# A change to a kernel

A Trainium2 kernel in raw Bass. Each change is traced through the code before it is run; then its result is given, and at the end why.

## The inputs

From the reference program:

~~~python
D_MODEL = 1024
BATCH = 1
SEQ = 512
DEPTH = 1
HEAD_DIM = 64
NSA_HEADS = 8
NSA_GROUPS = 2
NSA_HPG = NSA_HEADS // NSA_GROUPS
CMP_LEN = 32
CMP_STRIDE = 16
CMP_HIDDEN = 2 * HEAD_DIM
SLC_BLOCK = 64
SLC_TOPN = 8
WINDOW = 256
FORCE_BONUS = 1.0e4
DIFF_HEADS = 4
FOX_HEADS = 8
N_BRANCH = 3
BRANCH_WIDTH = 512
D_FF = 2816
CONV_W = 3
Q_BLOCK = 128
EPS = 1e-6
NEG = -1.0e30
NSA_Q = NSA_HEADS * HEAD_DIM
NSA_KV = 3 * 2 * NSA_GROUPS * HEAD_DIM
NSA_GATE = 3 * NSA_HEADS
DIFF_Q = DIFF_HEADS * 2 * HEAD_DIM
DIFF_K = DIFF_HEADS * 2 * HEAD_DIM
DIFF_V = DIFF_HEADS * 2 * HEAD_DIM
FOX_Q = FOX_HEADS * HEAD_DIM
FOX_K = FOX_HEADS * HEAD_DIM
FOX_V = FOX_HEADS * HEAD_DIM
FOX_F = FOX_HEADS
MERGE_G = N_BRANCH * D_MODEL
IN_SIZES = (NSA_Q, NSA_KV, NSA_GATE, DIFF_Q, DIFF_K, DIFF_V, FOX_Q, FOX_K, FOX_V, FOX_F, MERGE_G)
D_IN = NSA_Q + NSA_KV + NSA_GATE + DIFF_Q + DIFF_K + DIFF_V + FOX_Q + FOX_K + FOX_V + FOX_F + MERGE_G
kernel_name = "hybrid_nsa_diff_fox_convffn"
def setup_inputs(seed: int = 0) -> dict:
    key = jax.random.key(seed)
    ks = jax.random.split(key, 24)
    f32 = jnp.float32
    n = lambda k, shape, scale: (jax.random.normal(k, shape, f32) * scale)
    gain = lambda k, shape: 1.0 + 0.02 * jax.random.normal(k, shape, f32)
    L, hd = CMP_LEN, HEAD_DIM
    return {
        "x": jax.random.normal(ks[0], (BATCH, SEQ, D_MODEL), f32),
        "attn_norm_g": gain(ks[1], (DEPTH, D_MODEL)),
        "w_in": n(ks[2], (DEPTH, D_MODEL, D_IN), D_MODEL ** -0.5),
        "nsa_q_g": gain(ks[3], (DEPTH, hd)),
        "nsa_k_g": gain(ks[4], (DEPTH, 3, hd)),
        "cmp_pe": n(ks[5], (DEPTH, 2, L, hd), 0.02),
        "cmp_w1": n(ks[6], (DEPTH, 2, L * hd, CMP_HIDDEN), (L * hd) ** -0.5),
        "cmp_w2": n(ks[7], (DEPTH, 2, CMP_HIDDEN, hd), CMP_HIDDEN ** -0.5),
        "diff_q_g": gain(ks[8], (DEPTH, hd)),
        "diff_k_g": gain(ks[9], (DEPTH, hd)),
        "diff_lam": n(ks[10], (DEPTH, 4, hd), 0.1),
        "diff_subln_g": gain(ks[11], (DEPTH, 2 * hd)),
        "fox_q_g": gain(ks[12], (DEPTH, hd)),
        "fox_k_g": gain(ks[13], (DEPTH, hd)),
        "fox_b": jax.random.uniform(ks[14], (DEPTH, FOX_HEADS), f32, 1.0, 4.0),
        "w_br": n(ks[15], (DEPTH, N_BRANCH, BRANCH_WIDTH, D_MODEL), BRANCH_WIDTH ** -0.5),
        "w_o": n(ks[16], (DEPTH, D_MODEL, D_MODEL), D_MODEL ** -0.5),
        "ffn_norm_g": gain(ks[17], (DEPTH, D_MODEL)),
        "w_up": n(ks[18], (DEPTH, D_MODEL, 2 * D_FF), D_MODEL ** -0.5),
        "conv_w": n(ks[19], (DEPTH, CONV_W, D_FF), CONV_W ** -0.5),
        "conv_b": n(ks[20], (DEPTH, D_FF), 0.02),
        "w_down": n(ks[21], (DEPTH, D_FF, D_MODEL), D_FF ** -0.5),
    }
def setup_inputs(seed=0):
    import zlib
    import numpy as np
    out = dict(_drawn_inputs(seed))
    spreads = {}
    factors = {'attn_norm_g': 3.057,
     'nsa_q_g': 8.0,
     'nsa_k_g': 8.0,
     'cmp_pe': 8.0,
     'diff_q_g': 7.556,
     'diff_k_g': 6.541,
     'diff_subln_g': 6.041,
     'fox_q_g': 8.0,
     'fox_k_g': 8.0,
     'ffn_norm_g': 3.997,
     'conv_b': 5.638}
    for name, (base, spread) in spreads.items():
        noise = np.random.default_rng([zlib.crc32(name.encode()), seed]).standard_normal(out[name].shape)
        drawn = base * np.exp(spread * noise) if base else spread * noise
        out[name] = __import__('jax').numpy.asarray(drawn.astype(out[name].dtype))
    for name, factor in factors.items():
        out[name] = (out[name] * factor).astype(out[name].dtype)
    return out
~~~

## The kernel

This version passes the check below. Parts that the changes do not touch are left out, as marked.

~~~python
import concourse.bass as bass
from concourse import mybir
from contextlib import ExitStack
P = 128
S = 512
D = 1024
HD = 64
TT = S // P
KD = D // P
D_FF = 2816
NF = D_FF // P
NCMP = 31
# ... lines 13 to 18 left out
C_SUBLN = C_CONVB + NF
C_QG = C_SUBLN + 1
C_KG = C_QG + 3
# ... lines 22 to 24 left out
C_END = C_FOXB + 8
K_ID, K_D, K_W, K_M, K_DC, K_SEL, K_VALID, K_U = 0, 128, 640, 1152, 1280, 1408, 2432, 2433
K_END = 3329
NSA, DIFF, FOX = 0, 1, 2
# ... lines 29 to 31 left out
BLOCKS = [(NSA, PROJ[NSA][0])]
# ... lines 33 to 37 left out
BI = {n: i for i, n in enumerate(BLOCKS)}
# ... lines 39 to 52 left out
def span(u):
    kind, h, c, i = u
    s0 = max(0, i - 2) * P if kind == "win" else 0
    return s0, (i + 1) * P - s0
# ... lines 57 to 63 left out
def attention_events(m):
    U = len(units_of(m))
    per = U // TT
    t_lag, o_lag = (3, 4) if m == DIFF else (2, 3)
    at = {}
    def put(j, *event):
        at.setdefault(j, []).append(event)
# ... lines 71 to 76 left out
    def put_fill(j, f0, f1):
        put(j, "G", f0, f1)
        for f in range(f0, f1):
            if (f + 1) % (2 * GATE_STEPS) == 0:
                b = BI[(m, "gate0")] + f // (2 * GATE_STEPS) + 2
                for piece in range(4):
                    if m < FOX or b < BI[(m, "gate3")] + 2:
# ... lines 84 to 90 stand in the diff
        put(3, "OC", 0)
        for i in range(1, TT):
            put(per * i - 12, "SC", i)
# ... lines 94 to 107 left out
    for i in range(TT):
        last = per * (i + 1) - 1 + o_lag
        if m == DIFF:
            put(last, "SUB", i)
            put(last + 1, "SUN", i)
            if i < TT - 1:
# ... lines 114 to 120 stand in the diff
        out += [("G", FILL - tail, FILL - 8), ("OT", TT - 1), ("G", FILL - 8, FILL), ("W", BI[(m, "gate3")] + 2, None), ("WL", BI[(m, "gate3")] + 2, None)]
    else:
        out += [("P", 0, 0), ("P", 0, 1), ("OT", TT - 1), ("P", 1, 0), ("P", 1, 1)]
    return first + out
def build(nc, x, wblk, w1, w2, params, consts, out):
    f32, f32r = mybir.dt.float32, mybir.dt.float32r
    ACT, ALU, AX = mybir.ActivationFunctionType, mybir.AluOpType, mybir.AxisListType
    KB = 1024
    place, results = {}, [0] * 8
    def plan(key, bank):
        place[key] = (bank, results[bank])
        results[bank] += 1
    turn = 0
    def plan_t(key):
        nonlocal turn
        plan(key, 4 + turn % 2)
        turn += 1
    T_CHUNKS = {n: [0, 1] for n in ("nq0", "nq1", "slc", "win", "dq0", "dq1", "dk0", "dk1", "fq0", "fq1", "fk0", "fk1")}
# ... lines 139 to 145 stand in the diff
        for n, name in enumerate(PROJ[m]):
            if m == NSA or n > 0:
                plan_p(m, name)
            if n > 0:
                for c in T_CHUNKS.get(PROJ[m][n - 1], []):
# ... lines 151 to 158 stand in the diff
            if name == "slc":
                plan(("KCT",), 7)
                plan(("F",), 6)
        for e in EVENTS[m]:
# ... lines 163 to 167 left out
            elif e[0] == "G":
                for f in range(e[1], e[2]):
                    if f % GATE_STEPS == 0:
                        plan(("G", m, f // GATE_STEPS), f // GATE_STEPS % 2)
            elif e[0] == "A":
                plan_t(("A", m, e[1]))
# ... lines 174 to 180 stand in the diff
                plan(("OC", e[1], 0), 2)
                plan(("OC", e[1], 1), 3)
            elif e[0] == "OT":
# ... lines 184 to 191 left out
        for half in range(2):
# ... lines 193 to 206 left out
    with ExitStack() as ctx:
        base = -(-nc.sbuf_base // 64) * 64
        used = [0]
        def at(name, shape, dt, off):
            size = 4
            for s in shape[1:]:
                size *= s
            used[0] = max(used[0], off + size)
            return nc.alloc_sbuf_tensor_at(name, shape, dt, offset=base + off)
# ... lines 216 to 220 left out
        RX = 80 * KB
# ... lines 222 to 224 left out
        probT = at("probT", [P, 2, S], f32, RX + 12 * KB)
        bt = at("bt", [P, 2, S], f32, RX + 12 * KB)
        hid = at("hid", [P, TT, D], f32, RX)
# ... lines 228 to 243 stand in the diff
        merged = at("merged", [P, KD, S], f32, RA + 64 * KB)
        RM = RA + 64 * KB
        cx = at("cx", [P, 2, S], f32, RM)
        cpe = at("cpe", [P, 2, 16, 2, 32], f32, RM + 4 * KB)
        pc = at("pc", [P, 2, 2, 4, 32], f32, RM)
        pcT = at("pcT", [P, 2, P], f32, RM + 2 * KB)
        w2_sb = at("w2_sb", [P, 2, HD], f32, RM + 12 * KB)
# ... lines 251 to 258 stand in the diff
        slopeI = at("slopeI", [P, 8, P], f32r, RC)
        distD = at("distD", [P, S], f32r, RC + 4 * KB)
        distW = at("distW", [P, S], f32r, RC + 6 * KB)
# ... lines 262 to 276 left out
        RK = RC + 19 * KB
        ident = at("ident", [P, P], f32, RK)
        identr = at("identr", [P, P], f32r, RK + 512)
        par = at("par", [P, C_END], f32, RK + KB)
# ... lines 281 to 317 left out
        ps = [ctx.enter_context(nc.psum_tensor(f"ps{i}", [P, S], f32)) for i in range(8)]
        def sem(name):
            return ctx.enter_context(nc.semaphore(name))
        psum_full = [sem(f"psum_full{i}") for i in range(8)]
        psum_free = [sem(f"psum_free{i}") for i in range(8)]
# ... lines 323 to 339 left out
        hi_taken = sem("hi_taken")
# ... lines 341 to 357 left out
        merged_ready = sem("merged_ready")
        merged_hi, merged_lo = sem("merged_hi"), sem("merged_lo")
        out_ready, out_done = sem("out_ready"), sem("out_done")
        def free(eng, key):
            b, r = place[key]
            eng.wait_ge(psum_free[b], r + 1)
        def full(eng, key):
            b, r = place[key]
            eng.wait_ge(psum_full[b], r + 1)
# ... lines 367 to 376 left out
        def bank(key):
            return ps[place[key][0]]
# ... lines 379 to 387 left out
        hi_at = {k: n + 1 for n, k in enumerate(hi_order)}
        QK_CHUNK = {"nq0": 0, "nq1": 2, "slc": 4, "win": 6, "dq0": 0, "dq1": 2, "dk0": 4, "dk1": 6,
# ... lines 390 to 393 left out
        NORMS = [n for m, n in NORM_JOBS]
        rs_order = [("N", 0), "nq0", ("KC",), "nq1", "slc", "win", "dq0", "dq1", "dk0", "dk1"]
        rs_order += [("SUB", i) for i in range(TT)] + ["fq0", "fq1", "fk0", "fk1", ("N", 1)]
# ... lines 397 to 412 stand in the diff
            kind, h, c, i = u
            if kind == "slc":
                return h // 4 * 64, 64
# ... lines 416 to 422 left out
        def _(sp):
# ... lines 424 to 432 left out
            sp.dma_start(par[:, :], params).then_inc(par_in, 16)
# ... lines 434 to 455 left out
        def _(act):
# ... lines 457 to 477 left out
            def take_hi(key, dst, src, scale):
                full(act, key)
                nc.scalar.activation(dst, src, ACT.Copy, scale=scale).then_inc(hi_taken, 1)
            def inv_rms(dst, src, width):
                rows, n = src.shape[0], src.shape[1]
                link(nc.scalar.activation(lnv[0:rows, 0:n], src, ACT.Ln, scale=1.0 / width, bias=epsc[0:rows, :]))
                nc.scalar.activation(dst, lnv[0:rows, 0:n], ACT.Exp, scale=-0.5).then_inc(rstd_ready, 1)
            def post(m, name):
                if name in T_CHUNKS:
                    w = P if name in ("slc", "win") else 256
                    n = NORMS.index(name)
                    for half in range(2):
                        full(act, ("P", m, name, half))
                        src = bank(("P", m, name, half))[:, :].rearrange("p (t c) -> p t c", t=2)
# ... lines 492 to 498 left out
                elif name in ("dv0", "dv1", "fv0", "fv1"):
                    vc = 256 * int(name[2])
                    for half in range(2):
                        full(act, ("P", m, name, half))
                        b = place[("P", m, name, half)][0]
                        nc.scalar.activation(V[:, 2 * half:2 * half + 2, vc:vc + 256],
                                             ps[b][:, :].rearrange("p (t c) -> p t c", t=2), ACT.Copy).then_inc(psum_free[b], 1)
            def post_t(m, name):
                if name == "small":
                    act.wait_ge(const_ready, 1)
                    free(act, ("ST",))
                    nc.scalar.activation(gsm[:, :, :], smallt[:, :, 0:24], ACT.Exp, scale=-1.0).then_inc(small_a, 1)
                    act.wait_ge(small_v, 1)
                    link(nc.scalar.activation(lf1[:, :, :], logf[:, :, :], ACT.Abs))
                    link(nc.scalar.activation(lf1[:, :, :], lf1[:, :, :], ACT.Exp, scale=-1.0))
                    nc.scalar.activation(lf2[:, :, :], lf1[:, :, :], ACT.Ln, bias=1.0).then_inc(small_a, 1)
                    act.wait_ge(small_v, 3)
# ... lines 516 to 522 stand in the diff
                    b = place[("H", 0)][0]
                    nc.scalar.activation(chid[:, 0, 0:64], ps[b][:, 0:64], ACT.Gelu_apprx_tanh).then_inc(psum_free[b], 1)
                    full(act, ("H", 1))
                    b = place[("H", 1)][0]
# ... lines 527 to 529 left out
                    ins.then_inc(psum_free[b], 1)
                    nc.scalar.preload_act_table_set(LN_EXP)
                elif name == "nq1":
                    full(act, ("KC",))
                    nc.scalar.activation(ksq[:, :], bank(("KC",))[0:HD, 0:HD], ACT.Square).then_inc(ksq_ready, 1)
# ... lines 535 to 546 stand in the diff
            act.wait_ge(eps_set, 1)
            for t in range(TT):
                act.wait_ge(x_in[t], 16)
# ... lines 550 to 552 left out
                nc.scalar.activation(rstd[:, t:t + 1], lnv[:, t:t + 1], ACT.Exp, scale=-0.5).then_inc(rstd_ready, 1)
# ... lines 554 to 559 left out
            for m in (NSA, DIFF, FOX):
# ... lines 561 to 563 left out
                for n in range(1, len(PROJ[m])):
                    prev, name = PROJ[m][n - 1], PROJ[m][n]
                    if m == NSA or n > 1:
                        split(BI[(m, name)] + 1)
                        post(m, prev)
                    post_t(m, prev)
                    if m == NSA:
                        compression(name)
                post(m, PROJ[m][-1])
                for e in EVENTS[m]:
                    what, j = e[0], e[1] if len(e) > 1 else None
                    if what == "T":
                        post_t(m, PROJ[m][-1])
                    if what == "S":
                        s0, n = span(units[j])
                        b = place[("S", m, j)][0]
                        act.wait_ge(max_ready, unit_no(m, j) + 1)
                        nc.scalar.activation(prob[:, j % 4, 0:n], ps[b][:, 0:n], ACT.Exp, bias=nmx[:, j:j + 1],
                                             accum_out=lsum[:, j:j + 1]).then_inc(psum_free[b], 1)
                    elif what == "A" and pv_index(m, j) % 2 == 1:
                        s0, n = span(units[j])
                        b = place[("A", m, j)][0]
                        full(act, ("A", m, j))
                        nc.scalar.activation(probT[:, 1, 0:n], ps[b][:, 0:n], ACT.Copy).then_inc(psum_free[b], 1)
                    elif what == "G":
                        for f in range(e[1], e[2]):
                            if (f + 1) % GATE_STEPS == 0:
# ... lines 591 to 595 left out
                                nc.scalar.activation(gate[:, c, :], ps[b][:, :], ACT.Tanh, scale=0.5).then_inc(psum_free[b], 1)
# ... lines 597 to 615 left out
                    elif what == "OT":
                        b = place[("OT", m, j)][0]
                        full(act, ("OT", m, j))
                        nc.scalar.activation(oT_h[:, :, j * P:(j + 1) * P], ps[b][:, :].rearrange("p (k t) -> p k t", k=4), ACT.Copy,
                                             scale=par[:, C_SUBLN:C_SUBLN + 1] if m == DIFF else 1.0).then_inc(oT_hi, 1)
# ... lines 621 to 673 left out
        def _(dve):
# ... lines 675 to 683 left out
            def split(b, piece=None):
# ... lines 685 to 693 left out
                ins = nc.vector.tensor_tensor(wl[b % 2][:, cols], raw[b % 2][:, cols], wh[b % 2][:, cols].bitcast(f32), ALU.subtract)
# ... lines 695 to 698 left out
            def take_lo(key, dst, hi, src, scale):
                dve.wait_ge(hi_taken, hi_at[key])
                b = place[key][0]
                nc.vector.scalar_tensor_tensor(dst, src, scale, hi.bitcast(f32), ALU.mult, ALU.subtract).then_inc(psum_free[b], 1)
            def post(m, name):
                if name in T_CHUNKS:
# ... lines 705 to 716 left out
                    for half in range(2):
                        b = place[("P", m, name, half)][0]
                        src = ps[b][:, :].rearrange("p (t h c) -> p t h c", t=2, c=HD)[:, :, 0:nh, :]
                        r = rstd[:, 8 * half:8 * half + 8].rearrange("p (t h) -> p t h", t=2)[:, :, 0:nh].unsqueeze(3).to_broadcast([P, 2, nh, HD])
                        if kv:
                            dst = nrm[q % 2][:, 2 * half:2 * half + 2, :].rearrange("p t (g r c) -> p t g r c", g=2, r=2)
                            nc.vector.tensor_tensor(dst[:, :, :, 0, :], src, r, ALU.mult)
                            ins = nc.vector.tensor_tensor(dst[:, :, :, 1, :], src, r, ALU.mult)
                        else:
                            dst = nrm[q % 2][:, 2 * half:2 * half + 2, :].rearrange("p t (h c) -> p t h c", c=HD)
                            ins = nc.vector.tensor_tensor(dst, src, r, ALU.mult)
                        ins.then_inc(psum_free[b], 1)
                elif name == "cmp":
                    for kv in range(2):
# ... lines 731 to 741 left out
                        for g in range(2):
                            pairs = cx[:, g, :].rearrange("p (n r two) -> p two r n", r=8, two=2)[:, 0]
                            for r in range(2):
                                c0 = C_PE + 16 * kv + 8 * r
                                pe_ = par[:, c0:c0 + 8].unsqueeze(2).to_broadcast([P, 8, NCMP])
                                ins = nc.vector.tensor_tensor(cpe[:, kv, 8 * r:8 * r + 8, g, 0:NCMP], pairs[:, :, r:r + NCMP],
                                                              pe_, ALU.add)
                        ins.then_inc(cpe_ready, 1)
                elif name == "small":
                    full(dve, ("P", m, name, 0))
                    b = place[("P", m, name, 0)][0]
                    nc.vector.tensor_copy(smT[:, :], ps[b][0:32, :]).then_inc(psum_free[b], 1)
            def post_t(m, name):
                if name == "small":
# ... lines 756 to 758 left out
                    nc.vector.tensor_copy(smallt[:, :, :], ps[b][:, 0:P].rearrange("p (t c) -> p t c", t=TT)).then_inc(psum_free[b], 1)
                    free(dve, ("ST",))
                    fb = par[:, C_FOXB:C_FOXB + 8].unsqueeze(1).to_broadcast([P, TT, 8])
                    nc.vector.tensor_tensor(logf[:, :, :], smallt[:, :, 24:32], fb, ALU.add).then_inc(small_v, 1)
                    lv = par[:, C_LAM:C_LAM + 4 * HD].rearrange("p (a b c) -> p a b c", a=2, b=2)
                    nc.vector.tensor_tensor(lprod[:, :, :], lv[:, :, 0, :], lv[:, :, 1, :], ALU.mult).then_inc(small_v, 1)
                    dve.wait_ge(small_v, 2)
                    nc.vector.tensor_reduce(lamt[:, :], lprod[:, :, :], AX.X, ALU.add).then_inc(small_v, 1)
# ... lines 767 to 770 left out
                    link(nc.vector.tensor_scalar(lf1[:, :, :], logf[:, :, :], 0.0, None, ALU.min))
                    nc.vector.tensor_tensor(logf[:, :, :], lf1[:, :, :], lf2[:, :, :], ALU.subtract).then_inc(small_v, 1)
                    dve.wait_ge(small_a, 3)
# ... lines 774 to 781 stand in the diff
                    nc.vector.tensor_reduce(kss[:, :], ksq[:, :], AX.X, ALU.add).then_inc(kss_ready, 1)
                    link(nc.vector.memset(vblk[:, :, :], 0.0))
                    full(dve, ("VC",))
# ... lines 785 to 787 left out
                    ins.then_inc(psum_free[b], 1)
                    dve.wait_ge(rstd_ready, rs_at[("KC",)])
                    b = place[("KC",)][0]
# ... lines 791 to 803 stand in the diff
                                                   ALU.subtract).then_inc(psum_free[b], 1)
            nc.vector.memset(epsc[:, :], EPS).then_inc(eps_set, 1)
            for t in range(TT):
# ... lines 807 to 810 left out
                nc.vector.tensor_tensor(ss[:, t:t + 1], xss[:, t, 0:1], xss[:, t, 1:2], ALU.add).then_inc(x_sums, 1)
                dve.wait_ge(rstd_ready, t + 1)
                nc.vector.tensor_scalar(xn0[:, t, :], x0[:, t, :], rstd[:, t:t + 1], None, ALU.mult).then_inc(xn_ready, 1)
# ... lines 814 to 821 left out
            for m in (NSA, DIFF, FOX):
                units = units_of(m)
                for n in range(1, len(PROJ[m])):
                    prev, name = PROJ[m][n - 1], PROJ[m][n]
                    if m == NSA or n > 1:
                        split(BI[(m, name)] + 1)
                        post(m, prev)
                    post_t(m, prev)
                    if m == NSA:
                        compression(name)
                post(m, PROJ[m][-1])
                for e in EVENTS[m]:
                    what, j = e[0], e[1] if len(e) > 1 else None
                    if what == "T":
                        post_t(m, PROJ[m][-1])
                    if what in ("S", "C", "A", "O"):
                        kind, h, c, i = units[j]
                        s0, n = span(units[j])
                    if what == "S":
                        full(dve, ("S", m, j))
                        nc.vector.tensor_reduce(nmx[:, j:j + 1], bank(("S", m, j))[:, 0:n], AX.X, ALU.max, negate=True).then_inc(max_ready, 1)
                    elif what == "C":
                        free(dve, ("S", m, j))
                        if m == DIFF:
# ... lines 846 to 848 left out
                            dst = prob[:, 4 + (j // 2) % 2, 0:n]
                            link(nc.vector.tensor_scalar(dst, prob[:, (j - 1) % 4, 0:n], rl[:, j - 1:j], None, ALU.mult))
                            nc.vector.scalar_tensor_tensor(dst, prob[:, j % 4, 0:n], coef[:, j:j + 1], dst, ALU.mult, ALU.add).then_inc(comb_ready, 1)
# ... lines 852 to 856 left out
                    elif what == "A" and pv_index(m, j) % 2 == 0:
                        b = place[("A", m, j)][0]
                        full(dve, ("A", m, j))
                        nc.vector.tensor_copy(probT[:, 0, 0:n], ps[b][:, 0:n]).then_inc(psum_free[b], 1)
                    elif what == "O":
                        b = place[("O", m, j)][0]
                        full(dve, ("O", m, j))
                        dst = otok[:, i % 2, h * HD:(h + 1) * HD]
# ... lines 865 to 873 left out
                    elif what == "SC":
                        full(dve, ("SC", j))
                        b = place[("SC", j)][0]
                        src = ps[b][:, 0:256].rearrange("p (a e n) -> p e a n", a=4, e=2)
# ... lines 878 to 890 left out
                    elif what == "OC":
                        for k in range(2):
                            full(dve, ("OC", j, k))
                            b = place[("OC", j, k)][0]
                            dst = otok[:, j % 2, :].rearrange("p (a e c) -> p e a c", e=2, c=HD)[:, k]
                            nc.vector.tensor_copy(dst, ps[b][:, 0:256].rearrange("p (a c) -> p a c", a=4)).then_inc(psum_free[b], 1)
                    elif what == "SUB":
                        dve.wait_ge(sub_sq, j + 1)
                        nc.vector.tensor_reduce(hss[:, j, :], sq[:, 0, :].rearrange("p (h c) -> p h c", c=P), AX.X, ALU.add).then_inc(sub_sums, 1)
                    elif what == "SUN":
                        dve.wait_ge(rstd_ready, rs_at[("SUB", j)])
                        v = otok[:, j % 2, :].rearrange("p (h c) -> p h c", c=P)
                        nc.vector.tensor_tensor(v, v, rstd[:, 4 * j:4 * j + 4].unsqueeze(2).to_broadcast([P, 4, P]), ALU.mult).then_inc(sub_ready, 1)
                    elif what == "OT":
                        dve.wait_ge(oT_hi, TT * m + j + 1)
                        b = place[("OT", m, j)][0]
                        nc.vector.scalar_tensor_tensor(oT_l[:, :, j * P:(j + 1) * P], ps[b][:, :].rearrange("p (k t) -> p k t", k=4),
                                                       par[:, C_SUBLN:C_SUBLN + 1] if m == DIFF else 1.0,
                                                       oT_h[:, :, j * P:(j + 1) * P].bitcast(f32), ALU.mult, ALU.subtract).then_inc(psum_free[b], 1)
# ... lines 910 to 912 left out
                def merged_part(c):
                    dve.wait_ge(merged_hi, c + 1)
                    nc.vector.scalar_tensor_tensor(mT_l[:, c, :], merged[:, c, :], 0.5, mT_h[:, c, :].bitcast(f32), ALU.mult,
                                                   ALU.subtract).then_inc(merged_lo, 1)
                for c in range(KD):
                    free(dve, ("G", m, c))
# ... lines 919 to 933 stand in the diff
                        split(BI[(m, f"br{c // 4}")] + 2)
            def ffn_lo(k):
                take_lo(("N", 1, k), aT_l[:, k, :], aT_h[:, k, :], bank(("N", 1, k))[:, :], par[:, C_FFN + k:C_FFN + k + 1])
            nc.vector.memset(ones[:, :], 1.0).then_inc(diag_ready, 1)
            dve.wait_ge(h_in, 16)
            for n in range(4):
                for half in range(2):
                    full(dve, ("WO", n, half))
                    b = place[("WO", n, half)][0]
                    dst = hid[:, 2 * half:2 * half + 2, n * 256:(n + 1) * 256]
                    nc.vector.tensor_tensor(dst, ps[b][:, :].rearrange("p (t c) -> p t c", t=2), dst, ALU.add).then_inc(psum_free[b], 1)
# ... lines 945 to 951 left out
            nc.vector.tensor_reduce(ss[:, :], sst[:, :, :], AX.X, ALU.add).then_inc(sums_ready, 1)
            dve.wait_ge(rstd_ready, rs_at[("N", 1)])
            for t in range(TT):
                nc.vector.tensor_scalar(diag[:, t, :], ident[:, :], rstd[:, t:t + 1], None, ALU.mult).then_inc(diag_ready, 1)
            split(BI[("wo", 3)] + 2)
            full(dve, ("R",))
            nc.vector.tensor_copy(rstdT[:, :], bank(("R",))[:, :]).then_inc(psum_free[6], 1)
            free(dve, ("R",))
            with dve.Fori(0, N_UP) as i:
# ... lines 961 to 976 left out
                for c in range(2):
                    dve.wait_ge(psum_full[2 + c], i + (up0[2 + c] + 1))
                    dve.wait_ge(glr_ready, 2 * i + (c + 1))
                    nc.vector.tensor_tensor(av[:, c, :], gl[:, c, :], ps[2 + c][:, :], ALU.mult).then_inc(psum_free[2 + c], 1)
                for c in range(2):
                    dve.wait_ge(act_hi, 2 * i + (c + 1))
                    k = bass.ds(2 * i + c, 1)
                    nc.vector.tensor_tensor(actT_l[:, k, :].rearrange("p o n -> p (o n)"), av[:, c, :],
                                            actT_h[:, k, :].rearrange("p o n -> p (o n)").bitcast(f32), ALU.subtract).then_inc(act_lo, 1)
# ... lines 986 to 988 left out
            def finish(d):
                full(dve, ("YT", d))
                cols = slice(d * P, (d + 1) * P)
                nc.vector.tensor_tensor(outt[:, :, cols], bank(("YT", d))[:, :].rearrange("p (t c) -> p t c", t=TT), hid[:, :, cols],
                                        ALU.add).then_inc(out_ready, 1)
            for d in range(KD):
                if d % 2 == 1:
                    full(dve, ("Y", d))
                    b = place[("Y", d)][0]
                    nc.vector.tensor_copy(yT[:, d, :], ps[b][:, :]).then_inc(psum_free[b], 1)
                if d >= 2:
                    finish(d - 2)
            finish(KD - 2)
            finish(KD - 1)
# ... lines 1003 to 1008 stand in the diff
            nc.gpsimd.tensor_copy(distW[:, :], stage[:, K_W:K_W + S])
# ... lines 1010 to 1022 stand in the diff
                    pool.wait_ge(gelu_ready, 2 * i + (c + 1))
                    nc.gpsimd.tensor_tensor(gl[:, c, :], gl[:, c, :], rstdT[:, :], ALU.mult).then_inc(glr_ready, 1)
        @block.tensor
        def _(pe):
            def begin(key):
                b, r = place[key]
                if r:
                    pe.wait_ge(psum_free[b], r)
                return ps[b]
            def done(key, ins):
                ins.then_inc(psum_full[place[key][0]], 1)
            def passes(dst, a_h, a_l, b_h, b_l, start, stop):
                nc.tensor.matmul(dst, a_h, b_h, start=start, stop=False)
                nc.tensor.matmul(dst, a_h, b_l, start=False, stop=False)
                return nc.tensor.matmul(dst, a_l, b_h, start=False, stop=stop)
# ... lines 1038 to 1040 left out
            def project(b, keys, tiles=(0, 1)):
                h, l = weights(b, KD, 256)
                for key in keys:
                    half = key[3]
                    bk = begin(key) if 0 in tiles else bank(key)
                    for t in tiles:
                        rows = slice((2 * half + t) * P, (2 * half + t + 1) * P)
# ... lines 1048 to 1090 left out
                    done(("KCT",), nc.tensor.transpose(bk[:, 0:64], ktok[:, :, :].rearrange("n r c -> n (r c)"), ident[0:HD, 0:HD]))
# ... lines 1092 to 1104 left out
            for m in (NSA, DIFF, FOX):
                units = units_of(m)
                for n, name in enumerate(PROJ[m]):
# ... lines 1108 to 1131 left out
                    if m == NSA:
                        compression(name)
                def scores(j):
# ... lines 1135 to 1141 stand in the diff
                        nc.tensor.matmul(dst, sel[:, h, :], fT[:, 0:n], start=True, stop=False)
                        nc.tensor.matmul(bk[:, n - P:n], identr[:, :], causal[:, :], start=False, stop=False)
                    else:
                        dist = distW if kind == "win" else distD
                        sl = h if kind != "diff" else 2 * h + 1
# ... lines 1147 to 1154 stand in the diff
                    v0, vw = v_cols(u)
                    free(pe, ("A", m, q))
                    for name in PROJ[m]:
# ... lines 1158 to 1178 left out
                for e in EVENTS[m]:
# ... lines 1180 to 1191 left out
                    elif what == "A":
# ... lines 1193 to 1196 left out
                        s0, n = span(units[j])
# ... lines 1198 to 1201 left out
                    elif what == "SC":
                        rows = slice(j * P, (j + 1) * P)
                        if j == 0:
                            pe.wait_ge(const_ready, 1)
                            for name in ("nq0", "nq1"):
                                for c in range(2):
                                    free(pe, ("T", m, name, c))
                            for key in (("VC",), ("KCT",), ("F",)):
# ... lines 1210 to 1218 stand in the diff
                        transposes(("TC", j), [pc[:, j % 2, k].rearrange("p a n -> p (a n)") for k in range(2)])
                    elif what == "OC":
                        free(pe, ("TC", j))
                        for k in range(2):
                            bk = begin(("OC", j, k))
                            done(("OC", j, k), nc.tensor.matmul(bk[:, 0:256], pcT[:, k, :], vblk[:, :, :].rearrange("p a c -> p (a c)"),
                                                                start=True, stop=True))
# ... lines 1226 to 1250 left out
            for n in range(4):
# ... lines 1252 to 1255 left out
                for half, t, ks in steps:
                    key = ("WO", n, half)
                    bk = begin(key) if t == 0 and ks[0] == 0 else bank(key)
                    rows = slice((2 * half + t) * P, (2 * half + t + 1) * P)
                    for k in ks:
                        pe.wait_ge(merged_lo, k + 1)
                        ins = passes(bk[:, t * 256:(t + 1) * 256], mT_h[:, k, rows], mT_l[:, k, rows], h[:, k], l[:, k], k == 0, k == KD - 1)
                    if t == 1:
# ... lines 1264 to 1289 stand in the diff
            for t in range(TT):
                ins = nc.tensor.matmul(bk[:, t * P:(t + 1) * P], ones[:, :], diag[:, t, :], start=True, stop=True)
            done(("R",), ins)
# ... lines 1293 to 1328 left out
def pack_params(np, a):
# ... lines 1330 to 1335 left out
    rows = [np.broadcast_to(v.reshape(1, -1), (P, v.size)) for v in (a["diff_lam"][0], a["fox_b"][0])]
# ... lines 1337 to 1408 left out
~~~

## The check

Each version is built for the chip and then run in the instruction-level simulator with its race detector on. The run must end, and the outputs must be finite and agree with the reference within bounds. A version can fail by a data race, a semaphore race, a deadlock, NaN or inf, wrong values, a read of memory that it has not written, or a refusal by the build. The simulator fills memory that was never written with NaN and refuses most reads of bytes that still belong to an earlier tile. The race detector takes semaphore waits and drains, with what follows from them, as order. Queue order serves between TensorE's matmuls and transposes, except in the row-tile case below; on another engine it does not order a compute instruction's write after an earlier compute instruction's read, whatever the distance. It also counts as data races, when nothing orders them, two engines on one PSUM bank and 32-partition quadrant, reads included; two matmuls from different row tiles of one tiling mode into one bank and quadrant; and two Pool instructions in which different Q7 cores both read or both write the same 16 partitions, the cores being counted from each operand's start partition. A wait on an engine's compute instruction covers its earlier compute instructions. Most reads of SBUF or PSUM bytes last written under another tensor's name are refused, padding included.

## Change 1, to the kernel above

~~~diff
--- before.py
+++ after.py
@@ -84,7 +84,7 @@
                         put(j + 1 + piece, "W", b, piece)
                         put(j + 2 + piece, "WL", b, piece)
     if m == NSA:
-        put(-1, "SC", 0)
+        put(-2, "SC", 0)
         put(-1, "G", head, head + 8)
         put(1, "CN", 0)
         put(2, "TC", 0)
@@ -114,7 +114,7 @@
                 put(last + 3, "OT", i)
         elif i < TT - 1:
             put(last + 1, "OT", i)
-    order = {k: n for n, k in enumerate(("SC", "S", "C", "CN", "TC", "OC", "G", "A", "O", "SUB", "SUN", "OT", "WL", "W"))}
+    order = {k: n for n, k in enumerate(("S", "C", "CN", "TC", "OC", "G", "SC", "A", "O", "SUB", "SUN", "OT", "WL", "W"))}
     out = [e for j in sorted(at) for e in sorted(at[j], key=lambda e: order[e[0]])]
     first = [("G", 0, HEAD_FILL[m]), ("T",)]
     if m == FOX:
@@ -139,7 +139,7 @@
     EVENTS = {m: attention_events(m) for m in (NSA, DIFF, FOX)}
     def plan_p(m, name):
         for half in range(1 if name == "small" else 2):
-            plan(("P", m, name, half), (BI[(m, name)] % 2) * 2 + half)
+            plan(("P", m, name, half), 6 + half if name == "nq0" else (BI[(m, name)] % 2) * 2 + half)
     for k in range(KD):
         plan(("N", 0, k), k)
     for m in (NSA, DIFF, FOX):
@@ -151,8 +151,8 @@
                     plan_t(("T", m, PROJ[m][n - 1], c))
             if name == "nq0":
                 plan_t(("ST",))
-                plan(("H", 0), 6)
-                plan(("H", 1), 7)
+                plan(("H", 0), 0)
+                plan(("H", 1), 1)
             if name == "nq1":
                 plan(("KC",), 6)
                 plan(("VC",), 7)
@@ -174,7 +174,7 @@
             elif e[0] == "O":
                 plan(("O", m, e[1]), 2 + pv_index(m, e[1]) % 2)
             elif e[0] == "SC":
-                plan(("SC", e[1]), 6)
+                plan(("SC", e[1]), 7)
             elif e[0] == "TC":
                 plan_t(("TC", e[1]))
             elif e[0] == "OC":
@@ -228,16 +228,15 @@
         RA = 96 * KB
         stage = at("stage", [P, K_U], f32, RA)
         xn0 = at("xn0", [P, TT, D], f32, RA + 16 * KB)
-        q_h = at("q_h", [P, 4, S], f32r, RA)
-        q_l = at("q_l", [P, 4, S], f32r, RA + 8 * KB)
-        k_h = at("k_h", [P, 4, S], f32r, RA + 16 * KB)
-        k_l = at("k_l", [P, 4, S], f32r, RA + 24 * KB)
+        q_hl = at("q_hl", [P, 8, S], f32r, RA)
+        k_hh = at("k_hh", [P, 8, S], f32r, RA + 16 * KB)
+        k_l = at("k_l", [P, 4, S], f32r, RA + 32 * KB)
         oT_h = at("oT_h", [P, 4, S], f32r, RA)
         oT_l = at("oT_l", [P, 4, S], f32r, RA + 8 * KB)
         mT_h = at("mT_h", [P, KD, S], f32r, RA + 16 * KB)
         mT_l = at("mT_l", [P, KD, S], f32r, RA + 32 * KB)
-        V = at("V", [P, TT, S], f32, RA + 32 * KB)
-        biasC = at("biasC", [P, TT, 8, 32], f32r, RA + 40 * KB)
+        V = at("V", [P, TT, S], f32, RA + 40 * KB)
+        biasC = at("biasC", [P, TT, 8, 32], f32r, RA + 24 * KB)
         smT = at("smT", [32, S], f32, RX + 12 * KB)
         gate = at("gate", [P, KD, S], f32, RA + 48 * KB)
         w1_sb = at("w1_sb", [P, 2, 16, P], f32, RA + 48 * KB)
@@ -251,8 +250,8 @@
         chid = at("chid", [P, 2, P], f32, RM + 12 * KB + 512)
         ktok = at("ktok", [HD, 2, HD], f32, RM + 13 * KB + 512)
         ksq = at("ksq", [HD, HD], f32, RM + 11 * KB)
-        kc_h = at("kc_h", [P, 2, 2, 32], f32r, RM + 14 * KB)
-        kc_l = at("kc_l", [P, 2, 2, 32], f32r, RM + 14 * KB + 512)
+        kc_hh = at("kc_hh", [P, 2, 32], f32r, RM + 14 * KB)
+        kc_l = at("kc_l", [P, 2, 32], f32r, RM + 14 * KB + 256)
         vblk = at("vblk", [P, 4, HD], f32, RM + 15 * KB)
         sq = at("sq", [P, 2, S], f32, RA + 80 * KB)
         RC = RA + 84 * KB
@@ -397,16 +396,12 @@
         rs_at = {k: n + TT for n, k in enumerate(rs_order)}
         def operands(m, u):
             kind, h, c, i = u
-            s0, n = span(u)
             if kind in ("slc", "win"):
-                b, qc, kc = 64 * (h % 2), h // 2, (0 if kind == "slc" else 2) + h // 4
-            elif kind == "diff":
-                b, qc, kc = 64 * c, h, h
-            else:
-                b, qc, kc = 64 * (h % 2), h // 2, h // 2
-            return slice(b, b + 64), qc, kc
-        def head_rows(chunk):
-            return (q_h[:, chunk, :], q_l[:, chunk, :]) if chunk < 4 else (k_h[:, chunk - 4, :], k_l[:, chunk - 4, :])
+                kc = (0 if kind == "slc" else 2) + h // 4
+                return slice(64 * (h % 2), 64 * (h % 2) + 64), h, kc, kc
+            if kind == "diff":
+                h = 2 * h + c
+            return slice(64 * (h % 2), 64 * (h % 2) + 64), h, h, h // 2
         def unit_no(m, j):
             return sum(len(units_of(q)) for q in range(m)) + j
         def v_cols(u):
@@ -516,7 +511,22 @@
                     nc.scalar.activation(lame[:, :], lamt[:, :], ACT.Exp).then_inc(small_a, 1)
                 for c in T_CHUNKS.get(name, []):
                     g = GAIN[name]
-                    take_hi(("T", m, name, c), head_rows(QK_CHUNK[name] + c)[0], bank(("T", m, name, c))[:, :], par[:, g:g + 1])
+                    chunk = QK_CHUNK[name] + c
+                    key = ("T", m, name, c)
+                    if name in ("slc", "win"):
+                        take_hi(key, k_hh[:, chunk - 4, :], bank(key)[:, :], par[:, g:g + 1])
+                        continue
+                    full(act, key)
+                    for e in range(2):
+                        home = slice(64 * e, 64 * e + 64)
+                        src, gain = bank(key)[home, :], par[home, g:g + 1]
+                        if chunk < 4:
+                            ins = nc.scalar.activation(q_hl[home, 2 * chunk + e, :], src, ACT.Copy, scale=gain)
+                        else:
+                            for r in range(2):
+                                dst = k_hh[64 * r:64 * r + 64, 2 * (chunk - 4) + e, :]
+                                ins = nc.scalar.activation(dst, src, ACT.Copy, scale=gain)
+                    ins.then_inc(hi_taken, 1)
             def compression(name):
                 if name == "nq0":
                     full(act, ("H", 0))
@@ -535,12 +545,7 @@
                     act.wait_ge(kss_ready, 1)
                     inv_rms(rstd[0:HD, 0:1], kss[:, :], HD)
                 elif name == "slc":
-                    full(act, ("KCT",))
-                    for k in range(2):
-                        hd_ = slice(64 * k, 64 * k + 64)
-                        src = bank(("KCT",))[hd_, 0:64].rearrange("p (g n) -> p g n", g=2)
-                        ins = nc.scalar.activation(kc_h[hd_, :, k, :], src, ACT.Copy, scale=par[hd_, C_KG:C_KG + 1])
-                    ins.then_inc(hi_taken, 1)
+                    take_hi(("KCT",), kc_hh[:, :, :], bank(("KCT",))[:, 0:64].rearrange("p (g n) -> p g n", g=2), par[:, C_KG:C_KG + 1])
                     full(act, ("F",))
                     nc.scalar.activation(fT[0:8, :], bank(("F",))[0:8, :], ACT.Copy, scale=-1.0).then_inc(hi_taken, 1)
             nc.scalar.preload_act_table_set(LN_EXP)
@@ -774,8 +779,20 @@
                     link(nc.vector.scalar_tensor_tensor(neglam[:, :], lame[:, 1:2], -LAM_INIT, lame[:, 0:1], ALU.add, ALU.subtract))
                 for c in T_CHUNKS.get(name, []):
                     g = GAIN[name]
-                    hi, lo = head_rows(QK_CHUNK[name] + c)
-                    take_lo(("T", m, name, c), lo, hi, bank(("T", m, name, c))[:, :], par[:, g:g + 1])
+                    chunk = QK_CHUNK[name] + c
+                    key = ("T", m, name, c)
+                    if name in ("slc", "win"):
+                        take_lo(key, k_l[:, chunk - 4, :], k_hh[:, chunk - 4, :], bank(key)[:, :], par[:, g:g + 1])
+                        continue
+                    dve.wait_ge(hi_taken, hi_at[key])
+                    for e in range(2):
+                        home, other = slice(64 * e, 64 * e + 64), slice(64 - 64 * e, 128 - 64 * e)
+                        if chunk < 4:
+                            dst, hi = q_hl[other, 2 * chunk + e, :], q_hl[home, 2 * chunk + e, :]
+                        else:
+                            dst, hi = k_l[home, chunk - 4, :], k_hh[home, 2 * (chunk - 4) + e, :]
+                        ins = nc.vector.scalar_tensor_tensor(dst, bank(key)[home, :], par[home, g:g + 1], hi.bitcast(f32), ALU.mult, ALU.subtract)
+                    ins.then_inc(psum_free[place[key][0]], 1)
             def compression(name):
                 if name == "nq1":
                     dve.wait_ge(ksq_ready, 1)
@@ -791,13 +808,8 @@
                     nc.vector.tensor_scalar(ktok[:, 0, :], ps[b][0:HD, 0:HD], rstd[0:HD, 0:1], None, ALU.mult)
                     nc.vector.tensor_scalar(ktok[:, 1, :], ps[b][0:HD, 0:HD], rstd[0:HD, 0:1], None, ALU.mult).then_inc(psum_free[b], 1)
                 elif name == "slc":
-                    dve.wait_ge(hi_taken, hi_at[("KCT",)])
-                    for k in range(2):
-                        hd_ = slice(64 * k, 64 * k + 64)
-                        src = bank(("KCT",))[hd_, 0:64].rearrange("p (g n) -> p g n", g=2)
-                        ins = nc.vector.scalar_tensor_tensor(kc_l[hd_, :, k, :], src, par[hd_, C_KG:C_KG + 1], kc_h[hd_, :, k, :].bitcast(f32),
-                                                             ALU.mult, ALU.subtract)
-                    ins.then_inc(psum_free[place[("KCT",)][0]], 1)
+                    take_lo(("KCT",), kc_l[:, :, :], kc_hh[:, :, :], bank(("KCT",))[:, 0:64].rearrange("p (g n) -> p g n", g=2),
+                            par[:, C_KG:C_KG + 1])
                     dve.wait_ge(hi_taken, hi_at[("F",)])
                     b = place[("F",)][0]
                     nc.vector.scalar_tensor_tensor(fT[32:40, :], ps[b][0:8, :], -1.0, fT[0:8, :].bitcast(f32), ALU.mult,
@@ -919,15 +931,11 @@
                     full(dve, ("B", m, c))
                     pb = place[("B", m, c)][0]
                     dst = merged[:, c, :] if m == NSA else bt[:, c % 2, :]
+                    if m > NSA and c >= 2:
+                        dve.wait_ge(merged_ready, (m - 1) * KD + c - 1)
                     nc.vector.scalar_tensor_tensor(dst, gate[:, c, :], 1.0, ps[pb][:, :], ALU.add, ALU.mult).then_inc(psum_free[pb], 1)
                     if m == FOX and c > 0:
                         merged_part(c - 1)
-                    if m > NSA:
-                        free(dve, ("B", m, c))
-                        free(dve, ("B", NSA, c))
-                        if m == FOX:
-                            dve.wait_ge(merged_ready, c + 1)
-                        nc.vector.tensor_tensor(merged[:, c, :], merged[:, c, :], bt[:, c % 2, :], ALU.add).then_inc(merged_ready, 1)
                     if m == FOX and c == KD - 1:
                         merged_part(c)
                     if c % 4 == 3:
@@ -1003,6 +1011,7 @@
         @block.gpsimd
         def _(pool):
             pool.wait_ge(const_in, 32)
+            pool.wait_ge(psum_full[7], 1)
             nc.gpsimd.tensor_copy(valid[:, :], stage[:, K_VALID:K_VALID + 1])
             nc.gpsimd.tensor_copy(identr[:, :], stage[:, K_ID:K_ID + P])
             nc.gpsimd.tensor_copy(distD[:, :], stage[:, K_D:K_D + S])
@@ -1010,13 +1019,18 @@
             nc.gpsimd.tensor_copy(causal[:, :], stage[:, K_M:K_M + P])
             for h in range(8):
                 nc.gpsimd.tensor_scalar(biasC[:, :, h, :], stage[:, K_DC:K_DC + P].rearrange("p (t n) -> p t n", t=TT), SLOPES8[h], None, ALU.mult)
-            nc.gpsimd.memset(kc_h[:, :, :, :].bitcast(f32), 0.0)
-            nc.gpsimd.memset(kc_l[:, :, :, :].bitcast(f32), 0.0)
             nc.gpsimd.tensor_copy(sel[:, :, :].rearrange("p h n -> p (h n)"), stage[:, K_SEL:K_SEL + 1024])
             nc.gpsimd.memset(fT[:, :].bitcast(f32), 0.0)
             for h in range(8):
                 ins = nc.gpsimd.tensor_scalar(slopeI[:, h, :], stage[:, K_ID:K_ID + P], SLOPES8[h], None, ALU.mult)
             ins.then_inc(const_ready, 1)
+            for m in (DIFF, FOX):
+                for c in range(KD):
+                    free(pool, ("B", m, c))
+                    free(pool, ("B", NSA, c))
+                    if m == FOX:
+                        pool.wait_ge(merged_ready, c + 1)
+                    nc.gpsimd.tensor_tensor(merged[:, c, :], merged[:, c, :], bt[:, c % 2, :], ALU.add).then_inc(merged_ready, 1)
             pool.wait_ge(psum_free[6], place[("R",)][1] + 1)
             with pool.Fori(0, N_UP) as i:
                 for c in range(2):
@@ -1135,7 +1149,7 @@
                     u = units[j]
                     kind, h, c, i = u
                     s0, n = span(u)
-                    rows, qc, kc = operands(m, u)
+                    home, qh, kh, kl = operands(m, u)
                     bk = begin(("S", m, j))
                     dst = bk[:, 0:n]
                     if kind == "fox":
@@ -1147,8 +1161,8 @@
                         c0 = 384 - P * i + s0
                         nc.tensor.matmul(dst, slopeI[:, sl, :], dist[:, c0:c0 + n], start=True, stop=False)
                     t = slice(i * P, (i + 1) * P)
-                    done(("S", m, j), passes(dst, q_h[rows, qc, t], q_l[rows, qc, t], k_h[rows, kc, s0:s0 + n], k_l[rows, kc, s0:s0 + n],
-                                             False, True))
+                    nc.tensor.matmul(dst, q_hl[:, qh, t], k_hh[:, kh, s0:s0 + n], start=False, stop=False)
+                    done(("S", m, j), nc.tensor.matmul(dst, q_hl[home, qh, t], k_l[home, kl, s0:s0 + n], start=False, stop=True))
                 def values(q):
                     u = units[q]
                     s0, n = span(u)
@@ -1210,9 +1224,10 @@
                                 free(pe, key)
                         bk = begin(("SC", j))
                         nc.tensor.matmul(bk[:, 0:256], identr[:, :], biasC[:, j].rearrange("p h n -> p (h n)"), start=True, stop=False)
-                        for a in range(4):
-                            kh, kl = [t[:, a // 2].rearrange("p e n -> p (e n)") for t in (kc_h, kc_l)]
-                            ins = passes(bk[:, 64 * a:64 * a + 64], q_h[:, a, rows], q_l[:, a, rows], kh, kl, False, a == 3)
+                        for h in range(8):
+                            home, dst = slice(64 * (h % 2), 64 * (h % 2) + 64), bk[:, 32 * h:32 * h + 32]
+                            nc.tensor.matmul(dst, q_hl[:, h, rows], kc_hh[:, h // 4], start=False, stop=False)
+                            ins = nc.tensor.matmul(dst, q_hl[home, h, rows], kc_l[home, h // 4], start=False, stop=h == 7)
                         done(("SC", j), ins)
                     elif what == "TC":
                         pe.wait_ge(pc_ready, j + 1)
@@ -1264,26 +1279,24 @@
                         done(key, ins)
                 for k in range(max(0, 2 * n - 2), 2 * n):
                     ffn_transposes(k)
-            def up_chunk(i, b, c, ks=range(KD)):
+            def up_chunk(i, b, c, ks=range(KD), first=False):
                 h, l = [w[b][:, :].rearrange("p (k c) -> p k c", k=KD) for w in (wh, wl)]
                 bk = 2 * b + c
                 if ks[0] == 0:
                     pe.wait_ge(psum_free[bk], i + up0[bk])
                 cols = slice(c * P, (c + 1) * P)
                 for k in ks:
+                    if first:
+                        free(pe, ("N", 1, k))
                     ins = passes(ps[bk][:, :], h[:, k, cols], l[:, k, cols], aT_h[:, k], aT_l[:, k], k == 0, k == KD - 1)
                 if ks[-1] == KD - 1:
                     ins.then_inc(psum_full[bk], 1)
             pe.wait_ge(lo_ready, B_UP + 1)
-            for k in range(6):
-                free(pe, ("N", 1, k))
-            up_chunk(0, 0, 0, range(6))
+            up_chunk(0, 0, 0, range(6), first=True)
             ffn_transposes(6)
             ffn_transposes(7)
             up_chunk(0, 0, 1, range(6))
-            free(pe, ("N", 1, 6))
-            free(pe, ("N", 1, 7))
-            up_chunk(0, 0, 0, (6, 7))
+            up_chunk(0, 0, 0, (6, 7), first=True)
             up_chunk(0, 0, 1, (6, 7))
             pe.wait_ge(diag_ready, TT + 1)
             bk = begin(("R",))
~~~

### Trace

1. The hunks in order.
- `put(-2, "SC", 0)` and the new `order` move the SC events within the event list.
- `nq0` goes to banks 6 and 7, `H` to banks 0 and 1, and `SC` to bank 7.
- `q_hl` (16 KiB at RA) and `k_hh` (16 KiB at RA+16) replace the old pairs. `k_l` moves to RA+32, `V` to RA+40 and `biasC` to RA+24.
- `kc_hh` and `kc_l` lose their per-half dimension.
- `operands` returns new indices.
- ACT and DVE write the new hi/lo layouts, and the compression copies go through `take_hi` and `take_lo`.
- DVE drops the merged add and gains a wait on `merged_ready`. Pool gains the add, plus `pool.wait_ge(psum_full[7], 1)`.
- PE scores become one 128-row matmul and one 64-row matmul. SC does this for eight heads.
- `up_chunk` waits for each chunk's `N` as it goes.

2. Banks. `place` is counted in plan order, and both sides look up through `place`. Bank 7 holds ("N",0,7) as result 0, then the second half of `nq0`, then VC, KCT and the SC results. Bank 6 takes the first half of `nq0`, then KC and F. H uses `place[("H", 0)][0]` in the ACT code, so the move follows through. The S banks are among the left-out lines, so sharing of bank 7 between S and SC cannot be checked in full. ACT, DVE and PE walk the same `EVENTS`, which gives no visible cycle.

3. Space and overlap. `k_hh` is 8*512*4 = 16 KiB, at RA+16 to RA+32. `k_l` is 8 KiB, to RA+40. `V` is 8 KiB, to RA+48, where `gate` begins. `biasC` is 4*8*32*4 = 4 KiB, at RA+24 to RA+28. That is `k_hh` index 4 and 5, and also tile 2 of `xn0`. NSA fills `k_hh` only at index 0 to 3, so `biasC` survives until SC(3). Does Pool overwrite `xn0` before the transposes read it? `pool.wait_ge(psum_full[7], 1)` waits for ("N",0,7), planned last of the eight, and a wait covers earlier PE work. The PE loop itself is left out.

4. `q_hl` over `stage`. `stage` spans 2433*4 = 9732 bytes from RA. ACT writes `q_hl` in `post_t("nq0")`. In `post_t("small")` it has already executed `act.wait_ge(const_ready, 1)`, which comes after Pool's reads. `oT_h` and `oT_l` overlay `q_hl` with the same 512-column rows, so columns of tile j meet columns of tile j only, as the old pair did.

5. Arithmetic of scores. For chunk 0, e=0: ACT writes q hi to `q_hl[0:64, 0]` and DVE writes lo to `q_hl[64:128, 0]`. For e=1 the halves swap, at index 1. `k_hh` holds k hi in both halves, through `for r in range(2)` or through the duplicated `dst[:, :, :, 0/1, :]` of slc and win. The 128-row product is thus q_hi·k_hi + q_lo·k_hi, and the 64-row one adds q_hi·k_lo. For diff h=3, c=1: index 7, home 64, `k_l` index 3, which matches dk1 chunk 7 (7-4=3, e=1, `k_hh` index 7). For slc h=5: `k_hh` index 1, which is group 1. The values agree. Each DVE instruction has its SBUF tensor `hi` and pointer scalar both on `home`, and a different output half is allowed.

6. SC. The bias matmul covers columns 0 to 255 with start=True. Then each h issues a 128-row matmul and a 64-row one at `home`, into columns 32h. At h=0 the 64-row matmul uses rows 0 to 63, and at h=1 rows 64 to 127, into the same bank 7 and the same quadrants. These are two row tiles of one tiling mode on one bank, which the old code avoided with zero-padded 128-row operands. Is there an order between them? No semaphore lies between them. Only the 128-row matmul of h=1 does. Queue order to and from that full-array matmul may chain the two, because the exception concerns row tiles of one mode. The Trainium skill warns that different row tiles may not access one bank at the same time and that software must synchronise them. Suspicious, but not certain.

7. The merged add. DVE writes `bt[:, c % 2, :]`, then increments `psum_free[pb]`. Pool runs `free(pool, ("B", m, c))`, `free(pool, ("B", NSA, c))`, reads `bt` and `merged`, and increments `merged_ready`. Within DIFF: at c=2 DVE waits for (1-1)*8+2-1 = 1, so add 0 is done. At c=7 it waits for 6, so add 5 is done, the last user of slot 1. In FOX, c=2 waits for 9, which is DIFF's eight plus FOX's add 0. The steady state is right. FOX's Pool add waits for `c + 1`, so DIFF's write of `merged` chunk c precedes it.

8. The edges. `if m > NSA and c >= 2` leaves FOX c=0 and c=1 without a wait, while DIFF's adds 6 and 7 read slots 0 and 1. After DVE's DIFF wait for 6, nothing printed shows that adds 6 and 7 (counts 7 and 8) finished.

9. What else uses those bytes? `probT = at("probT", [P, 2, S], f32, RX + 12 * KB)` and `bt` have the same offset and shape. In FOX attention DVE runs `nc.vector.tensor_copy(probT[:, 0, 0:n], ...)` after `full(dve, ("A", m, j))`, and ACT writes `probT[:, 1, 0:n]` after `full(act, ("A", m, j))`. These waits reach PE, ACT and DVE work. In the old code the add was on DVE, whose later increments (such as those of `split` or `post`) let PE's answers cover it. Pool now increments only `merged_ready` between `const_ready` and `glr_ready`.

10. Could a Pool increment reach those writers by another route? The printed waits on `merged_ready` are Pool's own `c + 1` in FOX and DVE's, whose first FOX value comes in the B loop, after all FOX attention. The ACT use of `merged_ready` is in left-out lines, but `merged_hi` is needed only when FOX results merge. Slot 0 is read by add 6 of DIFF and slot 1 by add 7, each against a later `probT` write, with no chain. The distance in time does not count as order.

11. The rest. DVE's `merged_part(c - 1)` waits on `merged_hi`, supplied by ACT after the Pool add, and Pool needs only DVE's earlier `psum_free`, so no cycle appears. In `up_chunk`, `first=True` waits on `N` k before the reads of k, and the second chunk c=1 follows after those waits. Pool's `tensor_tensor` uses SBUF operands on all 128 partitions, so each Q7 core stays on its own partitions.

12. Weighing. The values work out and no deadlock is visible. The Pool read of `bt` in DIFF c=6 and 7 against FOX writes of `probT` is unordered on the printed lines, and step 6 adds a second possible race of the same class, met earlier. The forecast is a data race.

Verdict before the run: it fails with a data race (chance of passing: 9 in 100).

### Result

The version failed with a data race.

~~~text
PsumBankConflict: PSUM bank conflict (core 0): PE WRITE(ps7) and the earlier PE WRITE(ps7) both use PSUM bank 7, partitions 0-31, and nothing orders them: the earlier instruction is PE instruction #590 and engine PE is only synchronized with PE instructions through #555. PSUM collision: two Tensor Engine matmuls from different row tiles (stationary operands at SBUF partitions 0 and 64, tiling mode 64x128) write the same PSUM bank quadrant (partitions 0-127 and 0-127) without ordering. The PE array runs different row tiles of one tiling mode concurrently; on trn2 this is NRT error 1004 (PSUM_COLLISION) at 4 or more fp32 columns per matmul and silently wrong sums at 1-2 columns.
Prior Instruction I-4186 :  PE Matmult out=[dt.float32@ps7_set:[[512, 128], [1, 32]]] in=[dt.float32r@kc_l_88_set:[[64, 64], [1, 32]], dt.float32r@q_hl_66_set:[[4096, 64], [1, 128]]] start_tensor_calc=False stop_tensor_calc=False tile_size=(64, 128) tile_position=(0, 0) 
Current Instruction I-4188 :  PE Matmult out=[dt.float32@ps7_set+32:[[512, 128], [1, 32]]] in=[dt.float32r@kc_l_88_set+4096:[[64, 64], [1, 32]], dt.float32r@q_hl_66_set+262656:[[4096, 64], [1, 128]]] start_tensor_calc=False stop_tensor_calc=False tile_size=(64, 128) tile_position=(64, 0) 
~~~

## Trying a fix

Step 6 found it: in `SC`, I-4186 (h=0, `kc_l` rows 0-63) and I-4188 (h=1, rows 64-127) share ps7, and the 128-row matmul between orders neither. Zero-padded full-row `kc_l` operands keep one row tile. Steps 8-10's unordered `bt` reads are mended too: `merged_ready` 8 before FOX.

~~~diff
--- before.py
+++ after.py
@@ -252,5 +252,5 @@
         ksq = at("ksq", [HD, HD], f32, RM + 11 * KB)
         kc_hh = at("kc_hh", [P, 2, 32], f32r, RM + 14 * KB)
-        kc_l = at("kc_l", [P, 2, 32], f32r, RM + 14 * KB + 256)
+        kc_l = at("kc_l", [P, 2, 2, 32], f32r, RM + 14 * KB + 256)
         vblk = at("vblk", [P, 4, HD], f32, RM + 15 * KB)
         sq = at("sq", [P, 2, S], f32, RA + 80 * KB)
@@ -809,6 +809,11 @@
                     nc.vector.tensor_scalar(ktok[:, 1, :], ps[b][0:HD, 0:HD], rstd[0:HD, 0:1], None, ALU.mult).then_inc(psum_free[b], 1)
                 elif name == "slc":
-                    take_lo(("KCT",), kc_l[:, :, :], kc_hh[:, :, :], bank(("KCT",))[:, 0:64].rearrange("p (g n) -> p g n", g=2),
-                            par[:, C_KG:C_KG + 1])
+                    dve.wait_ge(hi_taken, hi_at[("KCT",)])
+                    for e in range(2):
+                        home = slice(64 * e, 64 * e + 64)
+                        src = bank(("KCT",))[home, 0:64].rearrange("p (g n) -> p g n", g=2)
+                        ins = nc.vector.scalar_tensor_tensor(kc_l[home, e, :, :], src, par[home, C_KG:C_KG + 1], kc_hh[home, :, :].bitcast(f32),
+                                                             ALU.mult, ALU.subtract)
+                    ins.then_inc(psum_free[place[("KCT",)][0]], 1)
                     dve.wait_ge(hi_taken, hi_at[("F",)])
                     b = place[("F",)][0]
@@ -937,4 +942,6 @@
                     if m == FOX and c > 0:
                         merged_part(c - 1)
+                    if m == DIFF and c == KD - 1:
+                        dve.wait_ge(merged_ready, KD)
                     if m == FOX and c == KD - 1:
                         merged_part(c)
@@ -1020,4 +1027,5 @@
             for h in range(8):
                 nc.gpsimd.tensor_scalar(biasC[:, :, h, :], stage[:, K_DC:K_DC + P].rearrange("p (t n) -> p t n", t=TT), SLOPES8[h], None, ALU.mult)
+            nc.gpsimd.memset(kc_l[:, :, :, :].bitcast(f32), 0.0)
             nc.gpsimd.tensor_copy(sel[:, :, :].rearrange("p h n -> p (h n)"), stage[:, K_SEL:K_SEL + 1024])
             nc.gpsimd.memset(fT[:, :].bitcast(f32), 0.0)
@@ -1226,7 +1234,7 @@
                         nc.tensor.matmul(bk[:, 0:256], identr[:, :], biasC[:, j].rearrange("p h n -> p (h n)"), start=True, stop=False)
                         for h in range(8):
-                            home, dst = slice(64 * (h % 2), 64 * (h % 2) + 64), bk[:, 32 * h:32 * h + 32]
+                            dst = bk[:, 32 * h:32 * h + 32]
                             nc.tensor.matmul(dst, q_hl[:, h, rows], kc_hh[:, h // 4], start=False, stop=False)
-                            ins = nc.tensor.matmul(dst, q_hl[home, h, rows], kc_l[home, h // 4], start=False, stop=h == 7)
+                            ins = nc.tensor.matmul(dst, q_hl[:, h, rows], kc_l[:, h % 2, h // 4], start=False, stop=h == 7)
                         done(("SC", j), ins)
                     elif what == "TC":
~~~

Every `SC` matmul now spans 128 rows; the zero half cancels q_lo against k_lo. `kc_l` takes 512 bytes and ends 256 before `vblk`. `const_ready` orders the memset before ACT's `hi_taken`, hence before DVE's writes. The wait for 8 follows DVE's last DIFF release, so Pool can reach it, and DVE's later increments carry it to PE and ACT. The left-out readers of `merged_ready` and the `xn0` transposes remain the risk. Chance of passing: 77 in 100.

The patched version passed the check.

The run confirms that the build and race detector accept both repairs together; it was not run on a chip. The full-row `SC` operands cure the named fault, at the price of a larger `kc_l` and a Pool memset. The DVE wait for 8 was not tested alone. It gives up DVE's overlap with Pool's last DIFF adds. Separate waits for 8 by DVE and ACT before their first FOX `probT` writes would likely also serve, as far as the printed lines show.

## Why change 1 failed

The rule, from the message and the stated check: queue order does not serve between row tiles of one tiling mode that write one PSUM bank and quadrant, and the checker takes no order from a full-row matmul between them. The kernel before the change used `q_h[:, a, rows]` with zero-filled `kc_h` and `kc_l`, so every `SC` matmul took all 128 rows.

On a chip, the Trainium skill's PSUM page says that row tiles of one mode on one bank and quadrant raise error 1004 at 4 or more columns. Whether a full-row matmul between them, as here, prevents that is open, so harm is unclear; not run.

The trace in hindsight. The main reason was another cause: step 12 rested first on `bt` against `probT` and called the real pair only "a second possible race". Step 6 did find that pair, with bank, quadrants and rows right.

Step 6's "Queue order to and from that full-array matmul may chain the two" does not hold for the checker, which flags the pair with exactly that matmul between them.

The `bt` race of steps 8 to 10 is likely, but neither the message nor the passing run settles it. The patched version closes it with one DVE wait for `merged_ready` to reach `KD`, 8, after the last DIFF release, which covers DIFF's adds 6 and 7; ACT is likely covered through PE's answers to DVE's later increments. Those steps rested partly on left-out ACT lines. Step 2 left S-bank sharing open on left-out lines.

To carry over. When a matmul with full, zero-padded rows is cut to 64 rows at alternating start partitions, check that no two different row tiles of one tiling mode write one PSUM bank and quadrant without order between them, consecutive or not. For this check, neither queue order nor a full-row matmul between them is that order.
